# A change to a kernel

A Trainium2 kernel in raw Bass. Each change is traced through the code before it is run; then its result is given, and at the end why.

## The inputs

From the reference program:

~~~python
D_MODEL = 1024
BATCH = 1
SEQ = 512
DEPTH = 1
DEC_BATCH = 1
DEC_SEQ = 256
PAST_LEN = 128
MIX_W = D_MODEL
ATT_W = MIX_W // 2
ATT_HEADS = 4
ATT_V_DIM = ATT_W // ATT_HEADS
ATT_QK_DIM = ATT_V_DIM // 2
ROT_DIM = ATT_QK_DIM // 4
ROPE_THETA = 500000.0
Q_BLOCK = 128
M_W = MIX_W - ATT_W
M_HEADS = 4
M_HEAD_DIM = M_W // M_HEADS
M_CHUNK = 128
CONV_K = 5
N_GATES = 4 * M_HEADS
SPLITS = (ATT_W, ATT_W, ATT_W, M_W, M_W, M_W, M_W, N_GATES)
PROJ_W = sum(SPLITS)
SPLIT_AT = tuple(sum(SPLITS[:j + 1]) for j in range(len(SPLITS) - 1))
PEER_HEADS = 8
PEER_QDIM = 256
PEER_HALF = PEER_QDIM // 2
N_KEYS = 128
N_EXPERTS = N_KEYS * N_KEYS
PEER_TOPK = 16
PEER_BLOCK = 128
PLE_DIM = 256
EPS = 1e-6
kernel_name = "hymba_diffattn_mlstm_peer_encoder"
_drawn_inputs = setup_inputs
def setup_inputs(seed: int = 0) -> dict:
    key = jax.random.key(seed)
    ks = jax.random.split(key, 24)
    f32 = jnp.float32
    nrm = lambda k, shape, scale: jax.random.normal(k, shape, f32) * scale
    gain = lambda k, shape: 1.0 + 0.02 * jax.random.normal(k, shape, f32)
    f_bias = jnp.linspace(3.0, 6.0, M_HEADS, dtype=f32)
    zb = jnp.zeros((M_HEADS,), f32)
    gate_off = jnp.stack([zb, f_bias, zb, f_bias])
    gate_bias = (0.1 * jax.random.normal(ks[6], (DEPTH, 4, M_HEADS), f32) + gate_off).reshape(DEPTH, N_GATES)
    return {
        "x_prompt": nrm(ks[0], (BATCH, SEQ, D_MODEL), 1.0),
        "x_sample": nrm(ks[1], (DEC_BATCH, DEC_SEQ, D_MODEL), 1.0),
        "p_prompt": nrm(ks[2], (DEPTH, BATCH, SEQ, PLE_DIM), 1.0),
        "p_sample": nrm(ks[3], (DEPTH, DEC_BATCH, DEC_SEQ, PLE_DIM), 1.0),
        "norm_mix": gain(ks[4], (DEPTH, D_MODEL)),
        "w_in": nrm(ks[5], (DEPTH, D_MODEL, PROJ_W), D_MODEL ** -0.5),
        "gate_bias": gate_bias,
        "conv_qk": nrm(ks[7], (DEPTH, CONV_K, 2 * M_W), CONV_K ** -0.5),
        "lambda_qk": nrm(ks[8], (DEPTH, 4, ATT_QK_DIM), 0.1),
        "attn_gain": gain(ks[9], (DEPTH, ATT_V_DIM)),
        "mlstm_gain": gain(ks[10], (DEPTH, M_W)),
        "w_out": nrm(ks[11], (DEPTH, MIX_W, D_MODEL), MIX_W ** -0.5),
        "norm_ffn": gain(ks[12], (DEPTH, D_MODEL)),
        "peer_wq": nrm(ks[13], (DEPTH, D_MODEL, PEER_HEADS * PEER_QDIM), D_MODEL ** -0.5),
        "peer_subkeys": nrm(ks[14], (DEPTH, PEER_HEADS, 2, N_KEYS, PEER_HALF), PEER_HALF ** -0.5),
        "peer_u": nrm(ks[15], (DEPTH, N_EXPERTS, D_MODEL), D_MODEL ** -0.5),
        "peer_v": nrm(ks[16], (DEPTH, N_EXPERTS, D_MODEL), PEER_HEADS ** -0.5),
        "norm_ple": gain(ks[17], (DEPTH, D_MODEL)),
        "ple_w_gate": nrm(ks[18], (DEPTH, D_MODEL, D_MODEL), D_MODEL ** -0.5),
        "ple_w_proj": nrm(ks[19], (DEPTH, PLE_DIM, D_MODEL), PLE_DIM ** -0.5),
        "norm_final": gain(ks[20], (D_MODEL,)),
    }
def setup_inputs(seed=0):
    import zlib
    import numpy as np
    out = dict(_drawn_inputs(seed))
    spreads = {}
    factors = {'attn_gain': 9.719,
     'mlstm_gain': 8.529,
     'norm_ffn': 9.068,
     'norm_ple': 64.0,
     'norm_final': 8.674}
    for name, (base, spread) in spreads.items():
        noise = np.random.default_rng([zlib.crc32(name.encode()), seed]).standard_normal(out[name].shape)
        drawn = base * np.exp(spread * noise) if base else spread * noise
        out[name] = __import__('jax').numpy.asarray(drawn.astype(out[name].dtype))
    for name, factor in factors.items():
        out[name] = (out[name] * factor).astype(out[name].dtype)
    return out
~~~

## The kernel

This version passes the check below. Parts that the changes do not touch are left out, as marked.

~~~python
from contextlib import ExitStack
import concourse.bass as bass
from concourse import mybir
ALU = mybir.AluOpType
ACT = mybir.ActivationFunctionType
AX = mybir.AxisListType
F32 = mybir.dt.float32
U32 = mybir.dt.uint32
BF16 = mybir.dt.bfloat16
P = 128
D = 1024
DC = D // P
NT = 6
TOK = NT * P
H = 4
HALF = 8
QK = 64
PH = 8
K16 = 16
NSLOT = PH * K16
# ... lines 21 to 24 left out
NK = 128
NGATE = 16
SCORE_RING = {"B": 2, "A": 4}
FIRST_TILE = {"B": 4, "A": 0}
TILES = {"B": 2, "A": 4}
ORDER = ("B", "A")
SEQS = [(0, 4), (4, 2)]
ND = 4
DTOK = ND * P
TU = 8
# ... lines 35 to 39 left out
NS = 2
URING = 3
BLOCKS = [("mq", 1536), ("mk", 2048), ("mv", 2560), ("mo", 3072), ("aq", 0), ("ak", 512), ("av", 1024)]
GATE0 = 3584
NIN = len(BLOCKS)
PER_SEQ = NIN + 2 + 4
CHOICE_STEPS = 2 * PH + 1 + PH + 4 + 1
NORMS = ("mixB", "mixA", "ffnB", "ffnA", "pleA", "pleB", "finA", "finB")
NORM_TILES = {"mixB": 2, "mixA": 4, "ffnB": 2, "ffnA": 4, "pleA": 4, "pleB": 2, "finA": 4, "finB": 2}
# ... lines 49 to 53 left out
def norms_before(k, event):
    earlier = NORMS[:NORMS.index(k)]
    tiles = sum(NORM_TILES[e] for e in earlier)
    return {"ssq": tiles, "var": tiles, "rstd": tiles, "hn": tiles, "trans": 2 * tiles, "hi": 2 * tiles, "hT": 2 * tiles}[event]
# ... lines 58 to 62 left out
    nt = TILES[s]
# ... lines 64 to 71 left out
    return [steps[len(steps) * i // n:len(steps) * (i + 1) // n] for i in range(n)]
def choice_steps(i):
# ... lines 74 to 80 stand in the diff
    del steps[:n]
    return out
def plan_mixing():
    search, second = SEARCH_FIRST[:], SECOND[:]
# ... lines 85 to 92 stand in the diff
        at["att", m] = take(dots, 1 if m % 2 and m > 2 else 0)
    for g in range(2 * TILES["A"]):
        if g < TILES["A"]:
            at["cat", g] = take(dots, 4 if g < 2 else 0)
        at["out", g] = take(dots, (2, 2, 2, 2, 4, 4, 2, 0)[g])
# ... lines 98 to 100 left out
def dots_at(plan, points):
    return sum(1 for p in points for step in plan[p] if step[0] == "dot")
# ... lines 103 to 117 left out
def plan_up(dots):
    at = [[] for _ in range(NK + 1)]
    sparse = dots[:]
    row = [("row", r // P, r % P) for r in range(NS * NSLOT)]
    cut = sum(1 for d in dots if d[1] == 0)
    sparse = dots[:cut] + [("coef", 0, 0)] + dots[cut:] + [("coef", 1, 0)] + row
    search = choice_steps(2)
# ... lines 125 to 128 left out
    for t in range(ND):
        search = choice_steps(3 + t) if t + 1 < ND else []
        n0 = FIRST + TILE_SLOTS * t
        at[n0] += [("tables", t, 0)]
        for i in range(TILE_SLOTS):
# ... lines 134 to 137 left out
            else:
                at[n0 + i] += take(sparse, 1 + (i % 3 == 2))
        if t + 1 < ND:
            at[n0 + TILE_SLOTS - 1] += [("scale", 3 + t, 0)]
    for n in range(FIRST + ND * TILE_SLOTS, NK - 1):
# ... lines 143 to 149 stand in the diff
UP_PLAN, LEFT = plan_up(LEFT)
TAIL_SHARE = (5, 5, 5, 5, 5, 4, 2, 0)
TAIL_ROWS = sum(TAIL_SHARE)
LAST_ROWS = LEFT[len(LEFT) - TAIL_ROWS:]
TAIL_PLAN = [take(LAST_ROWS, n) for n in TAIL_SHARE]
LEFT = LEFT[:len(LEFT) - TAIL_ROWS]
DOWN_PLAN = [LEFT[len(LEFT) * n // (NK - 2):len(LEFT) * (n + 1) // (NK - 2)] for n in range(NK - 2)] + [[], []]
def hymba_layer(nc, x_a, x_b, pT_a, pT_b, norm_mix, w_in, gate_w, gate_b, conv_w, lambda_qk, attn_gain,
# ... lines 158 to 160 left out
    with ctx:
# ... lines 162 to 167 left out
        def view(at, *dims):
            n = 1
            for d in dims:
                n *= d
            assert at + n <= WORDS, (at, dims)
            v = arena[:, at:at + n]
            if len(dims) == 2:
                return v.rearrange("p (a b) -> p a b", a=dims[0])
            if len(dims) == 3:
                return v.rearrange("p (a b c) -> p a b c", a=dims[0], b=dims[1])
            return v
        def halves(at, n, *dims):
            v = arena[:, at:at + n].bitcast(BF16)
            if len(dims) == 2:
                return v.rearrange("p (a b) -> p a b", a=dims[0])
            if len(dims) == 3:
                return v.rearrange("p (a b c) -> p a b c", a=dims[0], b=dims[1])
            return v
        X_AT, HT_AT, W_AT = 0, NT * D, NT * D + 4096
        PRE_AT = W_AT + 8192
# ... lines 188 to 191 left out
        WS_AT = AV_AT + 2048
# ... lines 193 to 197 left out
        ROW_AT = XN_AT + 2048
        assert ROW_AT + URING * D <= WORDS
# ... lines 200 to 205 stand in the diff
        catT = hT
        pre, aT, mT, att, vm, mo, av, ws = {}, {}, {}, {}, {}, {}, {}, {}
        for s in ORDER:
            nt = TILES[s]
            pre[s] = view(PRE_AT, 2 * H, nt * P + 4)
# ... lines 211 to 217 left out
        hn = view(WS_AT, 2, D)
# ... lines 219 to 236 left out
        sst = {"B": view(ROW_AT + 2560, 2, 2, P), "A": view(WS_AT + 1024, 4, 4, P)}
# ... lines 238 to 244 left out
        hF = {"B": hT["B"], "A": xs}
# ... lines 246 to 255 left out
        vbf = [arena[:, at:at + GRP * D].bitcast(BF16).rearrange("p (a k n) -> p a k n", a=2, k=GRP)
               for at in (UB_AT, PRE_AT)]
        vf = [view(at, GRP, D) for at in (AV_AT, MT_AT)]
        af = [view(at, GRP, DTOK) for at in (NOW_AT, CAND_AT)]
# ... lines 260 to 266 stand in the diff
        wbc3 = view(HT_AT + 3 * D, D)
        yt = view(UB_AT, 4, D)
        pT = view(NOW_AT, 2, TOK)
        wp = view(NOW_AT + 2 * TOK, 2, D)
# ... lines 271 to 333 left out
        topv = peer_tiny(PH, 2, K16)
        topi = peer_tiny(PH, 2, K16, dt=U32)
# ... lines 336 to 349 left out
        dots = peer_tiny(NS, NSLOT)
# ... lines 351 to 355 left out
        ps = ctx.enter_context(nc.psum_tensor("ps", [P, 8, 512], F32))
# ... lines 357 to 362 left out
        w_hi, w_split = sem("w_hi"), sem("w_split")
        w_stored = [sem(f"w_stored{i}") for i in range(2)]
        N = {e: sem(f"norm_{e}") for e in ("ssq", "var", "rstd", "hn", "trans", "hi", "hT")}
# ... lines 366 to 372 left out
        Q = {s: {n: once[n] if n in ONCE else sem(f"{n}_{s}") for n in MIXER} for s in ORDER}
# ... lines 374 to 376 left out
        score_out = {s: [sem(f"score_out{i}_{s}") for i in range(SCORE_RING[s])] for s in ORDER}
        now_ready, chosen = sem("now_ready"), sem("chosen")
# ... lines 379 to 401 left out
        def x_rows(t):
            src = x_a if t < 4 else x_b
            r = (t if t < 4 else t - 4) * P
# ... lines 405 to 411 stand in the diff
        v_blocks = peer_v.rearrange("(a b) d -> a b d", b=NK)
        def w_source(n):
            if n >= 2 * PER_SEQ:
                i = n - 2 * PER_SEQ
                return ple_w_gate[:, 512 * i:512 * i + 512]
            i = n % PER_SEQ
            if i < NIN:
                c = BLOCKS[i][1]
                return w_in[:, c:c + 512]
            if i < NIN + 2:
# ... lines 422 to 427 stand in the diff
            s, i = ORDER[n // PER_SEQ], n % PER_SEQ
            if i < NIN:
                return Q[s]["proj_done"], proj_end(s, i)
            if i < NIN + 2:
# ... lines 432 to 436 left out
        def _(sp):
            def load_raw(n, part):
# ... lines 439 to 453 stand in the diff
            load_x(4)
            sp.dma_start(wbc, row_of(norm_mix)).then_inc(wbc_ready, 16)
            load_x(5)
            sp.dma_start(gw_raw.rearrange("p (c k n) -> p c k n", c=DC, k=2), gate_w.rearrange("(c p) k n -> p c k n", p=P)).then_inc(gw_ready, 16)
# ... lines 458 to 473 left out
            sp.wait_ge(N["hn"], norms_before("mixA", "hn") + 4)
            sp.dma_start(lq, lambda_qk.rearrange("(o a) b -> o a b", o=1).to_broadcast([P, 4, QK])).then_inc(lam_ready, 16)
            for s in ORDER:
                nt = TILES[s]
                first = w_index(s, 0)
                if s == "B":
                    load_raw(3, 1)
                    for n in range(4, NIN + 3):
                        load_raw(n, 0)
                        store_block(n - 2)
                        load_raw(n, 1)
                    load_raw(NIN + 3, 0)
# ... lines 486 to 492 stand in the diff
                    sp.wait_ge(Q[s]["bc_done"], ONCE["bc_done"] + H)
# ... lines 494 to 501 left out
                    sp.wait_ge(Q[s]["out_done"], 2 * nt)
# ... lines 503 to 514 stand in the diff
            def load_v(h):
                if h >= 4:
# ... lines 517 to 528 left out
            for n in range(NK):
                if n == EARLY_V:
                    sp.wait_ge(Q["A"]["ps_copied"], 2 * PH)
                    for i in range(4):
                        sp.wait_ge(score_out["A"][i], 16 * PH // 2)
# ... lines 534 to 576 left out
        def _(pool):
# ... lines 578 to 598 left out
            def masks(s, h, j):
                n, nt = TILES[s] * h + j, TILES[s]
                for d in range(2):
                    pool.wait_ge(Q[s]["w_exp"], 2 * n + d + 1)
                    w = ws[s][:, d, j, j * P:(j + 1) * P]
                    sign = 1 if d == 0 else -1
# ... lines 605 to 615 stand in the diff
                if k == 0 and r < NS * NSLOT:
                    pool.wait_ge(idx_ready, i + 1)
                if free:
                    pool.wait_ge(row_used, free)
                g.indirect_dma_start(out=u_rows[place], out_offset=None, in_=peer_u if r < NS * NSLOT else peer_v,
                                     in_offset=bass.IndirectOffsetOnAxis(ap=idx[:, i, k:k + 1], axis=0),
                                     ).then_inc(row_ready[place], 16)
            pads("B")
            for slot in SLOTS["B"]:
                for kind, h, j in slot:
                    if kind == "weights":
                        masks("B", h, j)
# ... lines 628 to 639 stand in the diff
                        masks("A", h, j)
                while sent < EARLY and (PLACES[sent][1] == 0 or slot_of[PLACES[sent][1] - 1] < i):
                    gather(sent)
                    sent += 1
            for r in range(sent, EARLY):
                gather(r)
            pool.wait_ge(Q["A"]["num_done"], H * TILES["A"])
# ... lines 647 to 650 left out
            sent = done + 2
            for q in range(2 * PH):
                pool.wait_ge(Q["A"]["ps_copied"], q + 1)
# ... lines 654 to 660 left out
        def _(pe):
            def norm_transposes(k, tiles, out_of):
                for i, t in enumerate(tiles):
                    pe.wait_ge(N["hn"], norms_before(k, "hn") + i + 1)
                    for half in range(2):
                        n = 2 * i + half
                        if n >= 2:
                            pe.wait_ge(N["hT"], norms_before(k, "hT") + n - 1)
                        src = out_of[:, i % 2]
# ... lines 670 to 672 left out
                        mm.then_inc(N["trans"], 1)
            def contract(out, lhs, rhs, n=DC):
                for c in range(n):
                    mm = nc.tensor.matmul(out, lhs(c), rhs(c), start=(c == 0), stop=(c == n - 1))
                return mm
# ... lines 678 to 684 left out
            def contract3(out, lhs, rhs, block=None, lo=0, hi=DC):
                for c in range(lo, hi):
                    if block is not None:
                        wait_block(block, c)
                    for a, b in PASSES:
                        mm = nc.tensor.matmul(out, lhs(a, c), rhs(b, c), start=(c == 0 and a + b == 0),
                                              stop=(c == DC - 1 and a == 1))
                return mm
# ... lines 693 to 957 left out
            for k, tiles in (("pleA", range(4)), ("pleB", range(4, NT))):
                norm_transposes(k, tiles, hn2)
                pe.wait_ge(N["hT"], norms_before(k, "hT") + 2 * len(tiles))
                pe.wait_ge(ple_ready, 48)
                for i in range(2):
                    n = 2 * PER_SEQ + i
                    wait_block(n)
                    for t in tiles:
# ... lines 966 to 972 stand in the diff
        def _(act):
            a = nc.scalar
            def norm(k, tiles, scratch, loaded=0, ready=None):
                def root(i):
                    act.wait_ge(N["var"], norms_before(k, "var") + i + 1)
                    c = slice(tiles[i], tiles[i] + 1)
                    a.activation(rstd[:, c], var[:, c], ACT.Sqrt).then_inc(N["rstd"], 1)
                for i, t in enumerate(tiles):
# ... lines 981 to 984 left out
                    if i >= 1:
                        act.wait_ge(N["ssq"], norms_before(k, "ssq") + i)
                    a.activation(scratch, X[:, t], ACT.Square, accum_out=ssq[:, t:t + 1]).then_inc(N["ssq"], 1)
# ... lines 988 to 1001 stand in the diff
                if n == NIN:
                    act.wait_ge(consts_ready, 16 * 4)
                    act.wait_ge(lam_done, 1)
                for part in range(2):
                    b = 2 * n + part
# ... lines 1007 to 1023 stand in the diff
                for f in range(4 if name in ("mq", "mk") else nt):
                    act.wait_ge(q["proj_done"], grp + 1)
                    src = ps[:, 2 + grp % 4, :]
                    if name in ("mq", "mk"):
                        c = f + (4 if name == "mk" else 0)
                        a.activation(pre[s][:, c, 2:2 + nt * P], src[:, 0:nt * P], ACT.Copy).then_inc(q["proj_copied"], 1)
                    elif name == "mv":
                        a.activation(vm[s][:, f, :, 0:P], src.rearrange("p (h e) -> p h e", h=H), ACT.Copy).then_inc(q["proj_copied"], 1)
                    else:
                        a.activation(mo[s][:, f], src, ACT.Sigmoid).then_inc(q["proj_copied"], 1)
                    grp += 1
                return grp
            def forget(s):
                q = Q[s]
                act.wait_ge(q["gate_abs"], ONCE["gate_abs"] * (s == "A") + 1)
                a.activation(gates[s]["e"], gates[s]["e"], ACT.Exp, scale=-1.0).then_inc(q["gate_exp"], 1)
                act.wait_ge(q["gate_exp"], ONCE["gate_exp"] * (s == "A") + 1)
                a.activation(gates[s]["e"], gates[s]["e"], ACT.Ln, bias=1.0).then_inc(q["gate_ln"], 1)
            def columns(s):
                q, t0, nt = Q[s], FIRST_TILE[s], TILES[s]
# ... lines 1044 to 1047 left out
                a.activation(acol[:, t0:t0 + nt].rearrange("p t n -> p (t n)"), ps[:, 6, 0:nt * 36], ACT.Copy).then_inc(q["cols_done"], 1)
                a.activation(floor[:, t0:t0 + nt].rearrange("p t n -> p (t n)"), ps[:, 7, 0:nt * 36], ACT.Exp, scale=-1.0).then_inc(q["cols_done"], 1)
                act.wait_ge(q["cols_done"], ONCE["cols_done"] * (s == "A") + 2)
            def mixing_slots(s, fill):
                q, t0, nt = Q[s], FIRST_TILE[s], TILES[s]
                def mlstm_exps(h, j):
# ... lines 1054 to 1056 left out
                    for d in range(2):
                        lo, hi = (j * P, nt * P) if d == 0 else (0, (j + 1) * P)
                        src = ps[:, 2 * d, lo:hi] if s == "A" else ps[:, 1, 256 * d + lo:256 * d + hi]
                        r = 32 * d + h
                        a.activation(ws[s][:, d, j, lo:hi], src, ACT.Exp, bias=acol[:, t0 + j, r:r + 1]).then_inc(q["w_exp"], 1)
                def qk_copy(u):
                    act.wait_ge(q["qk_trans"], u + 1)
                    t, part = u % nt, u // nt
                    a.activation(aT[s][:, H * part:H * part + H, t * P:(t + 1) * P],
                                 ps[:, 5, :].rearrange("p (c n) -> p c n", c=4), ACT.Copy).then_inc(q["qk_copied"], 1)
                for slot, between in enumerate(SLOTS[s]):
# ... lines 1068 to 1073 left out
                    src = ps[:, 6 + grp % 2, :]
# ... lines 1075 to 1087 left out
            def attend(s):
                q, t0, nt = Q[s], FIRST_TILE[s], TILES[s]
# ... lines 1090 to 1105 left out
                def take_att(m):
# ... lines 1107 to 1113 left out
                    a.activation(junk_sq, ps[:, 6 + m % 2, 0:P], ACT.Square, scale=r0, accum_out=ass_[:, col:col + 1]).then_inc(q["att_done"], 1)
# ... lines 1115 to 1121 left out
            def mix_out(s):
                q, t0, nt = Q[s], FIRST_TILE[s], TILES[s]
# ... lines 1124 to 1127 left out
                for t in range(nt):
                    for k in range(2):
                        act.wait_ge(q["ctrans"], ONCE["ctrans"] * (s == "A") + 2 * t + k + 1)
                        a.activation(catT[s][:, 0, H * k:H * k + H, t * P:(t + 1) * P],
                                     ps[:, 6 * (t % 2) + k, :].rearrange("p (c n) -> p c n", c=4), ACT.Copy).then_inc(q["cat_hi"], 1)
                if s == "B":
                    cast_w(NIN + 2)
            def queries(s):
                q, t0, nt = Q[s], FIRST_TILE[s], TILES[s]
                k = "ffn" + s
                def take_scores(h):
                    act.wait_ge(q["ps_done"], ONCE["ps_done"] * (s == "A") + h + 1)
# ... lines 1140 to 1145 stand in the diff
                        act.wait_ge(q["ps_copied"], h + 1)
                        act.dma_start(scr_s[0:4, :, h].rearrange("t p n -> p t n"), sst[s][:, h % ring],
                                      ).then_inc(score_out[s][h % ring], 16)
                norm(k, range(t0, t0 + nt), junk, ready=(q["out_added"], nt + 1, 1))
# ... lines 1150 to 1152 left out
                for h in range(2 * PH):
# ... lines 1154 to 1156 left out
                    elif h == 0:
                        act.wait_ge(subk_ready, 16 * (1 + ORDER.index(s)))
                    a.activation(qT[s][:, h % 2], ps[:, 2 + h % 2, 0:nt * P], ACT.Copy).then_inc(q["pq_copied"], 1)
                    if h >= 1:
# ... lines 1161 to 1166 stand in the diff
                take_scores(2 * PH - 1)
            def cast_u(n):
                act.wait_ge(u_ready[n % 4], 16 * (n // 4 + 1))
                if n < 2:
                    act.wait_ge(row_used, WIDE)
                if n >= 4:
# ... lines 1173 to 1184 stand in the diff
                    if kind == "cand" and i + 1 < NT and i != 1:
                        load_scores(i + 1)
                    elif kind == "shift":
                        act.wait_ge(best_ready, i + 1)
                        a.activation(gate, bestv.rearrange("p a b -> p (a b)"), ACT.Exp).then_inc(gate_e, 1)
                    elif kind == "coef":
                        act.wait_ge(dots_done, i + 1)
                        a.activation(coef[:, i], dots[:, i], ACT.Gelu).then_inc(coef_gelu, 1)
# ... lines 1193 to 1196 left out
            a.activation(gw[:, 0].rearrange("p c k n -> p (c k n)"), gw_raw, ACT.Copy).then_inc(gw_split, 1)
# ... lines 1198 to 1212 left out
            cast_w(5)
            mixing_slots("B", nothing)
            attend("B")
# ... lines 1216 to 1222 stand in the diff
                if i == 0:
# ... lines 1224 to 1235 stand in the diff
            queries("A")
            for t in range(2 * PH):
                background(MIX_PLAN["wq", t])
# ... lines 1239 to 1245 left out
            def evacuate(u):
# ... lines 1247 to 1250 left out
                for b in range(2):
                    at = TU * (u % 4) + 4 * b
                    ins = a.activation(gst[p % 2][:, :, at:at + 4].rearrange("p k t -> p t k"),
                                       ps[:, 2 + 2 * (u % 2) + b, :].rearrange("p (t k) -> p t k", t=4), ACT.Copy)
                ins.then_inc(g_evac, 1)
# ... lines 1256 to 1258 left out
            act.wait_ge(N["hT"], norms_before("pleA", "hT"))
# ... lines 1260 to 1270 left out
            def cast_v(n):
# ... lines 1272 to 1276 left out
                a.activation(vbf[b][:, 0, k], vf[b][:, k], ACT.Copy).then_inc(vh_done, 1)
            def cast_product(n):
                b, k = n // GRP % 2, n % GRP
                act.wait_ge(weighed, n + 1)
                a.activation(abf[b][:, 0, k], af[b][:, k], ACT.Copy).then_inc(ah_done, 1)
# ... lines 1282 to 1290 left out
            def gates_of(lo, hi):
                for g in range(lo, hi):
                    act.wait_ge(pg_done, g + 1)
                    if g >= 2:
# ... lines 1295 to 1306 stand in the diff
            norm("finB", range(4, NT), junk2, ready=(pp_used, 11, 1))
        @block.vector
        def _(dve):
            v = nc.vector
            steps = [0]
            def link(ins):
                steps[0] += 1
                ins.then_inc(dve_step, 1)
                dve.wait_ge(dve_step, steps[0])
            def variance(k, tiles, i):
                c = slice(tiles[i], tiles[i] + 1)
                dve.wait_ge(N["ssq"], norms_before(k, "ssq") + i + 1)
                link(v.tensor_scalar(var[:, c], ssq[:, c], 1.0 / D, EPS, ALU.mult, ALU.add))
                v.reciprocal(var[:, c], var[:, c]).then_inc(N["var"], 1)
            def scaled(k, tiles, i, gain, loads, into):
                t = tiles[i]
                dve.wait_ge(N["rstd"], norms_before(k, "rstd") + i + 1)
# ... lines 1324 to 1327 left out
                if k == "pleB":
                    dve.wait_ge(N["trans"], norms_before("pleA", "trans") + 2 * (i + 3))
                elif k == "finB":
                    dve.wait_ge(y_out[0], 16 * 4)
                elif k != "finA" and i >= 2:
                    dve.wait_ge(N["trans"], norms_before(k, "trans") + 2 * (i - 1))
                elif k == "mixA":
                    dve.wait_ge(N["trans"], norms_before("mixB", "trans") + 2 * (i + 1))
# ... lines 1336 to 1345 stand in the diff
                for part in range(2):
                    b = 2 * n + part
                    dve.wait_ge(w_hi, b + 1)
                    if NIN <= n < NIN + 2:
                        for c in range(4):
                            ins = v.scalar_tensor_tensor(Ws[n % 2][:, 1, 4 * part + c], raw[b % 3][:, c],
# ... lines 1352 to 1359 stand in the diff
                for i in range(ahead):
                    variance(k, tiles, i)
                for i in range(len(tiles) + 1):
                    if i + ahead < len(tiles):
                        variance(k, tiles, i + ahead)
                    if i >= 1:
# ... lines 1366 to 1376 stand in the diff
                                    ALU.add).then_inc(q["gates_copied"], 1)
                dve.wait_ge(q["gates_copied"], ONCE["gates_copied"] * (s == "A") + 2)
                v.scalar_tensor_tensor(gates[s]["e"], gates[s]["f"], -1.0, gates[s]["f"], ALU.mult, ALU.max).then_inc(q["gate_abs"], 1)
            def convolve(s, c):
# ... lines 1381 to 1383 left out
                for k in range(5):
                    w = convw[:, c, k:k + 1]
                    if k == 0:
                        ins = v.tensor_scalar(dst, pre[s][:, c, 0:n], w, None, ALU.mult)
                    else:
                        ins = v.scalar_tensor_tensor(dst, pre[s][:, c, k:k + n], w, dst, ALU.mult, ALU.add)
                    if k < 4:
                        link(ins)
                ins.then_inc(q["conv_done"], 1)
# ... lines 1393 to 1403 left out
            KSCALE = float(P) ** -0.5
            def mixing_slots(s, fill):
                q, t0, nt = Q[s], FIRST_TILE[s], TILES[s]
# ... lines 1407 to 1420 left out
                def mlstm_weights(h, j):
# ... lines 1422 to 1424 left out
                    for d in range(2):
                        lo, hi = (j * P, nt * P) if d == 0 else (0, (j + 1) * P)
                        w = ws[s][:, d, j, lo:hi]
                        ins = v.scalar_tensor_tensor(w, ps[:, 3, lo:hi], KSCALE, w, ALU.mult, ALU.mult)
# ... lines 1429 to 1484 left out
            def mix_out(s, fill):
                q, t0, nt = Q[s], FIRST_TILE[s], TILES[s]
# ... lines 1487 to 1500 left out
                def low_cat(t):
                    for k in range(2):
                        dve.wait_ge(q["cat_hi"], ONCE["cat_hi"] * (s == "A") + 2 * t + k + 1)
                        at = (slice(None), slice(H * k, H * k + H), slice(t * P, (t + 1) * P))
                        v.tensor_tensor(catT[s][:, 1][at], ps[:, 6 * (t % 2) + k, :].rearrange("p (c n) -> p c n", c=4),
                                        catT[s][:, 0][at], ALU.subtract).then_inc(q["cat_done"], 1)
# ... lines 1507 to 1526 left out
            def split_u(n):
                dve.wait_ge(uh_done, n + 1)
                x = uf[:, n % 4].rearrange("p (c n) -> p c n", c=DC)
                v.tensor_tensor(ul[n % 4], x, uh[n % 4], ALU.subtract).then_inc(u_split, 1)
            def queries(s, fill):
                q, t0, nt = Q[s], FIRST_TILE[s], TILES[s]
                k = "ffn" + s
                tiles = range(t0, t0 + nt)
                variance(k, tiles, nt - 1)
                for i in range(nt - 2, nt):
                    scaled(k, tiles, i, wbc, 2 + ORDER.index(s), norm_out[k])
                    if i >= 2:
                        low_parts(k, i - 2)
# ... lines 1540 to 1550 stand in the diff
                link(v.max(vals[:, 0:8], x))
                v.max_index(inds[:, 0:8], vals[:, 0:8], x)
                link(v.match_replace(x, vals[:, 0:8], x, NEG))
                link(v.max(vals[:, 8:16], x))
                return v.max_index(inds[:, 8:16], vals[:, 8:16], x)
            def background(plan):
# ... lines 1557 to 1569 stand in the diff
                                        topv[:, :, 0, 0:4].unsqueeze(3).to_broadcast([P, PH, 4, K16]),
                                        topv[:, :, 1].unsqueeze(2).to_broadcast([P, PH, 4, K16]), ALU.add)
                        link(v.tensor_tensor(cand[:, :, 4 * K16:NCAND].rearrange("p h (i j) -> p h i j", j=4),
                                             topv[:, :, 0, 4:K16].unsqueeze(3).to_broadcast([P, PH, K16 - 4, 4]),
# ... lines 1574 to 1578 left out
                    elif kind == "look":
                        half, e = ((0, e1), (1, e2))[k // 2]
# ... lines 1581 to 1608 left out
                    elif kind == "scale":
# ... lines 1610 to 1613 left out
                        into = gate_of[:, i].rearrange("p (h n) -> p h n", h=PH) if i < NS else g3
# ... lines 1615 to 1647 left out
            def fill(point, n):
                background(MIX_PLAN[point, n])
# ... lines 1650 to 1788 left out
        for kind in range(2):
# ... lines 1790 to 1792 left out
    half = np.arange(0, 2 * HALF, 2, dtype=np.float32) / np.float32(2 * HALF)
# ... lines 1794 to 1818 left out
~~~

## The check

Each version is built for the chip and then run in the instruction-level simulator with its race detector on. The run must end, and the outputs must be finite and agree with the reference within bounds. A version can fail by a data race, a semaphore race, a deadlock, NaN or inf, wrong values, a read of memory that it has not written, or a refusal by the build. The simulator fills memory that was never written with NaN and refuses most reads of bytes that still belong to an earlier tile.

## Change 1, to the kernel above

~~~diff
--- before.py
+++ after.py
@@ -74,7 +74,7 @@
     return ([("keys", i, q) for q in range(2 * PH)] + [("cand", i, 0)] + [("best", i, h) for h in range(PH)]
             + [("look", i, k) for k in range(4)] + [("shift", i, 0)])
 SECOND = choice_steps(1)
-SEARCH_FIRST = choice_steps(0) + [("scale", 0, 0)]
+SEARCH_FIRST = choice_steps(0)[2 * PH:] + [("scale", 0, 0)]
 DOTS = [("dot", r // P, r % P) for r in range(NS * NSLOT)]
 def take(steps, n):
     out = steps[:n]
@@ -85,8 +85,8 @@
     dots = DOTS[:]
     at = {}
     for c in range(2 * H):
-        at["conv", c] = take(search, 2 if c else 0)
-    at["middle", 0] = take(search, len(search))
+        at["conv", c] = take(search, 2)
+    at["middle", 0] = take(dots, 6)
     for i in range(3 * TILES["A"]):
         at["slot", i] = take(dots, 2)
     for m in range(H * TILES["A"]):
@@ -143,7 +143,7 @@
         at[n] += take(sparse, 3)
     return at, sparse
 MIX_PLAN, LEFT = plan_mixing()
-EARLY = dots_at(MIX_PLAN, [("slot", i) for i in range(3 * TILES["A"])])
+EARLY = dots_at(MIX_PLAN, [("middle", 0)] + [("slot", i) for i in range(3 * TILES["A"])])
 LATER = [("att", m) for m in range(H * TILES["A"])] + [("cat", t) for t in range(TILES["A"])] + [("out", g) for g in range(2 * TILES["A"])]
 WIDE = EARLY + dots_at(MIX_PLAN, LATER + [("wq", q) for q in range(12)])
 PLACES = row_places(EARLY, WIDE)
@@ -200,6 +200,8 @@
         X = view(X_AT, NT, D)
         W = view(W_AT, 2, DC, 512)
         Ws = [halves(W_AT + b * 4096, 4096, 2, DC, 512) for b in range(2)]
+        Xs = halves(X_AT, 4096, 2, DC, 512)
+        Ws_of = lambda n: Ws[n % 2] if n < PER_SEQ else Xs
         raw = [view(at, 4, 512) for at in (PRE_AT + 2 * H * 260, MT_AT + 2048, CAND_AT)]
         gw_raw = view(AV_AT + 1024, DC * 2 * 36)
         hT = {"B": halves(NOW_AT, 2 * P * DC, 2, DC, 2 * P), "A": halves(HT_AT, 4 * P * DC, 2, DC, 4 * P)}
@@ -260,7 +262,7 @@
         abf = [arena[:, at:at + GRP * DTOK].bitcast(BF16).rearrange("p (a k n) -> p a k n", a=2, k=GRP)
                for at in (XN_AT, WS_AT + 2048 + 1024)]
         assert AV_AT + GRP * D <= WS_AT + 2048 and WS_AT + 2048 + 1024 + GRP * DTOK <= SEL_AT
-        hT_all = view(PRE_AT, DC, TOK)
+        hT_all = halves(PRE_AT, DC * TOK, 2, DC, TOK)
         hn2 = view(HT_AT, 2, D)
         junk2 = view(HT_AT + 2 * D, D)
         wbc2 = view(WS_AT + 2048, D)
@@ -405,7 +407,7 @@
             return src[r:r + P, :]
         def row_of(w):
             return w.rearrange("(a n) -> a n", a=1).to_broadcast([P, D])
-        scr_w = nc.dram_tensor("scr_w", (PER_SEQ, P, DC * 512), F32, kind="Internal").ap()
+        scr_w = nc.dram_tensor("scr_w", (PER_SEQ + 2, P, DC * 512), F32, kind="Internal").ap()
         scr_s = nc.dram_tensor("scr_scores", (NT, P, 2 * PH, P), F32, kind="Internal").ap()
         scr_a = nc.dram_tensor("scr_gelu", (NK, P, DTOK), F32, kind="Internal").ap()
         scr_g = nc.dram_tensor("scr_gates", (PARTS, P, NK, PART), F32, kind="Internal").ap()
@@ -422,6 +424,8 @@
                 return w_out[:, 512 * (i - NIN):512 * (i - NIN) + 512]
             i -= NIN + 2
             return peer_wq[:, 512 * i:512 * i + 512]
+        def raw_source(n):
+            return w_source(n if n < PER_SEQ else n + PER_SEQ)
         def w_index(s, i):
             return PER_SEQ * ORDER.index(s) + i
         def block_read(n):
@@ -439,15 +443,15 @@
                 b = 2 * n + part
                 if b >= 3:
                     sp.wait_ge(w_split, b - 2)
-                sp.dma_start(raw[b % 3], w_source(n).rearrange("(c p) n -> p c n", p=P)[:, 4 * part:4 * part + 4],
+                sp.dma_start(raw[b % 3], raw_source(n).rearrange("(c p) n -> p c n", p=P)[:, 4 * part:4 * part + 4],
                              ).then_inc(raw_ready[b % 3], 16)
             def store_block(n):
                 sp.wait_ge(w_split, 2 * (n + 1))
-                sp.dma_start(scr_w[n], W[:, n % 2].rearrange("p c n -> p (c n)")).then_inc(w_stored[n % 2], 16)
+                src = W[:, n % 2].rearrange("p c n -> p (c n)") if n < PER_SEQ else view(X_AT, 4096)
+                sp.dma_start(scr_w[n], src).then_inc(w_stored[n % 2], 16)
             def load_block(n):
                 sp.wait_ge(*block_read(n - 2))
-                src = scr_w[n - PER_SEQ].rearrange("p (c n) -> p c n", c=DC) if n < 2 * PER_SEQ else \
-                    w_source(n).rearrange("(c p) n -> p c n", p=P)
+                src = scr_w[n - PER_SEQ].rearrange("p (c n) -> p c n", c=DC)
                 sp.dma_start(W[:, n % 2], src).then_inc(w_ready[n % 2], 16)
             def load_x(t):
                 sp.dma_start(X[:, t], x_rows(t)).then_inc(x_ready[t], 16)
@@ -486,7 +490,7 @@
                     store_block(NIN + 1)
                 else:
                     for i in range(2):
-                        sp.wait_ge(w_stored[i], 16 * ((PER_SEQ + 1 - i) // 2))
+                        sp.wait_ge(w_stored[i], 16 * ((PER_SEQ + 3 - i) // 2))
                     for n in range(first, first + NIN + 2):
                         load_block(n)
                 if s == "A":
@@ -503,12 +507,12 @@
                 sp.dma_start(subk[s], subkeysT).then_inc(subk_ready, 16)
                 if s == "B":
                     load_raw(NIN + 3, 1)
-                    for n in range(NIN + 4, PER_SEQ):
+                    for n in range(NIN + 4, PER_SEQ + 2):
                         load_raw(n, 0)
                         store_block(n - 2)
                         load_raw(n, 1)
-                    store_block(PER_SEQ - 2)
-                    store_block(PER_SEQ - 1)
+                    store_block(PER_SEQ)
+                    store_block(PER_SEQ + 1)
                 else:
                     for n in range(first + NIN + 2, first + PER_SEQ):
                         load_block(n)
@@ -605,11 +609,9 @@
                     g.affine_select(out=w, in_=w, compare_op=ALU.is_ge, fill=0.0, base=0,
                                     pattern=[[sign, P]], channel_multiplier=-sign).then_inc(Q[s]["w_mask"], 1)
             def scores_out(s):
-                t0, nt = FIRST_TILE[s], TILES[s]
                 for q in range(2 * PH):
                     pool.wait_ge(Q[s]["ps_copied"], q + 1)
-                    pool.dma_start(scr_s[t0:t0 + nt, :, q].rearrange("t p n -> p t n"), sst[s][:, q % 2],
-                                   ).then_inc(score_out[s][q % 2], 16)
+                    pool.dma_start(scr_s[5, :, q], sst[s][:, q % 2, 1]).then_inc(score_out[s][q % 2], 16)
             def gather(r):
                 place, free, _ = PLACES[r]
                 i, k = divmod(r % (NS * NSLOT), NSLOT)
@@ -628,12 +630,14 @@
             pool.wait_ge(Q["B"]["att_mm"], 2 * H)
             pool.wait_ge(Q["B"]["num_done"], 2 * H)
             scores_out("B")
-            pool.wait_ge(w_split, 2 * PER_SEQ)
+            pool.wait_ge(w_split, 2 * (PER_SEQ + 2))
             pads("A")
             for i in range(2):
                 pool.wait_ge(score_out["B"][i], 16 * PH)
-            slot_of = [i for i in range(3 * TILES["A"]) for step in MIX_PLAN["slot", i] if step[0] == "dot"]
-            sent = 0
+            slot_of = [-1] * 6 + [i for i in range(3 * TILES["A"]) for step in MIX_PLAN["slot", i] if step[0] == "dot"]
+            for r in range(6):
+                gather(r)
+            sent = 6
             for i, slot in enumerate(SLOTS["A"]):
                 for kind, h, j in slot:
                     if kind == "weights":
@@ -966,7 +970,8 @@
                         g = 2 * tiles[0] + len(tiles) * i + t - tiles[0]
                         if g >= 2:
                             pe.wait_ge(pp_used, g - 1)
-                        contract(ps[:, 2 + 2 * (g % 2), :], lambda c: hT_all[:, c, t * P:(t + 1) * P], lambda c: W[:, n % 2, c, :])
+                        contract3(ps[:, 2 + 2 * (g % 2), :], lambda a, c: hT_all[:, a, c, t * P:(t + 1) * P],
+                                  lambda b, c: Ws[n % 2][:, b, c, :])
                         contract(ps[:, 3 + 2 * (g % 2), :], lambda c: pT[:, c, t * P:(t + 1) * P],
                                  lambda c: wp[:, c, 512 * i:512 * i + 512], 2).then_inc(pg_done, 1)
         @block.scalar
@@ -988,14 +993,18 @@
                     if i >= 1:
                         root(i - 1)
                 root(len(tiles) - 1)
-            def norm_halves(k, n, into):
+            def norm_halves(k, n, into, first=0):
                 for i in range(2 * n):
-                    t, half = i // 2, i % 2
+                    t, half = first + i // 2, i % 2
                     act.wait_ge(N["trans"], norms_before(k, "trans") + i + 1)
                     a.activation(into[:, 0, 4 * half:4 * half + 4, t * P:(t + 1) * P],
                                  ps[:, half, :].rearrange("p (c n) -> p c n", c=4), ACT.Copy).then_inc(N["hi"], 1)
             def cast_w(n):
-                if n >= 2:
+                if n == PER_SEQ:
+                    act.wait_ge(N["hn"], norms_before("mixA", "hn") + 4)
+                elif n > PER_SEQ:
+                    act.wait_ge(w_stored[PER_SEQ % 2], 16 * (PER_SEQ // 2 + 1))
+                elif n >= 2:
                     act.wait_ge(*block_read(n - 2))
                     act.wait_ge(w_stored[n % 2], 16 * (n // 2))
                 out_proj = NIN <= n < NIN + 2
@@ -1007,17 +1016,11 @@
                     act.wait_ge(raw_ready[b % 3], 16 * (b // 3 + 1))
                     if out_proj:
                         for c in range(4):
-                            ins = a.activation(Ws[n % 2][:, 0, 4 * part + c], raw[b % 3][:, c], ACT.Copy,
+                            ins = a.activation(Ws_of(n)[:, 0, 4 * part + c], raw[b % 3][:, c], ACT.Copy,
                                                scale=again08 if part == 0 else mgain[:, c:c + 1])
                     else:
-                        ins = a.activation(Ws[n % 2][:, 0, 4 * part:4 * part + 4], raw[b % 3], ACT.Copy)
+                        ins = a.activation(Ws_of(n)[:, 0, 4 * part:4 * part + 4], raw[b % 3], ACT.Copy)
                     ins.then_inc(w_hi, 1)
-            def norm_copies(k, n, into, first=0):
-                for i in range(2 * n):
-                    t, half = first + i // 2, i % 2
-                    act.wait_ge(N["trans"], norms_before(k, "trans") + i + 1)
-                    a.activation(into[:, 4 * half:4 * half + 4, t * P:(t + 1) * P],
-                                 ps[:, half, :].rearrange("p (c n) -> p c n", c=4), ACT.Copy).then_inc(N["hT"], 1)
             def take_projection(s, i, grp):
                 q, nt = Q[s], TILES[s]
                 name = BLOCKS[i][0]
@@ -1140,6 +1143,8 @@
                     ring = SCORE_RING[s]
                     if h >= ring:
                         act.wait_ge(score_out[s][h % ring], 16 * (h // ring))
+                        if s == "B":
+                            act.wait_ge(chosen, h - 1)
                     a.activation(sst[s][:, h % ring], ps[:, 6 + h % 2, 0:nt * P].rearrange("p (t n) -> p t n", t=nt),
                                  ACT.Copy).then_inc(q["ps_copied"], 1)
                     if s == "A":
@@ -1161,6 +1166,8 @@
                         take_scores(h - 1)
                     if s == "B" and h in (3, 7):
                         cast_w(NIN + 4 + h // 4)
+                    if s == "B" and h in (9, 13):
+                        cast_w(PER_SEQ + h // 12)
                     if h == 2 * PH - 2 and s == "A":
                         for n in range(2):
                             cast_u(n)
@@ -1173,12 +1180,11 @@
                     act.wait_ge(up_done, n - 3)
                 a.activation(uh[n % 4], uf[:, n % 4].rearrange("p (c n) -> p c n", c=DC), ACT.Copy).then_inc(uh_done, 1)
             def load_scores(i):
-                if i == 0 or i == 2:
-                    s = "B" if i == 0 else "A"
+                if i == 1 or i == 2:
+                    s = "B" if i == 1 else "A"
                     for k in range(SCORE_RING[s]):
                         act.wait_ge(score_out[s][k], 16 * 2 * PH // SCORE_RING[s])
-                if i:
-                    act.wait_ge(chosen, i)
+                act.wait_ge(chosen, 2 * PH - 1 + i)
                 act.dma_start(now, scr_s[TOPK_TILE[i]].rearrange("p q n -> p (q n)")).then_inc(now_ready, 16)
             def background(steps):
                 for kind, i, k in steps:
@@ -1216,7 +1222,6 @@
             act.wait_ge(consts_ready, 16 * 4)
             mix_out("B")
             queries("B")
-            load_scores(0)
             grp = 0
             for i in range(2):
                 grp = take_projection("A", i, grp)
@@ -1224,12 +1229,9 @@
                     forget("A")
             for c in range(2 * H):
                 background(MIX_PLAN["conv", c])
-            early = len(MIX_PLAN["middle", 0]) // 2
             grp = take_projection("A", 2, grp)
-            background(MIX_PLAN["middle", 0][:early])
             columns("A")
             grp = take_projection("A", 3, grp)
-            background(MIX_PLAN["middle", 0][early:])
             mixing_slots("A", lambda point, n: background(MIX_PLAN[point, n]))
             attend("A")
             mix_out("A")
@@ -1295,12 +1297,12 @@
                         act.wait_ge(pp_used, g - 1)
                     a.activation(sig[:, g % 2], ps[:, 2 + 2 * (g % 2), :], ACT.Sigmoid).then_inc(pg_sig, 1)
             norm("pleA", range(4), junk2, ready=(x_done, 1, 1))
-            norm_copies("pleA", 4, hT_all)
+            norm_halves("pleA", 4, hT_all)
             gates_of(0, 7)
             act.wait_ge(row_used, 2 * NS * NSLOT)
             norm("pleB", range(4, NT), junk2)
             gates_of(7, 8)
-            norm_copies("pleB", 2, hT_all, 4)
+            norm_halves("pleB", 2, hT_all, 4)
             act.wait_ge(pp_used, 8)
             norm("finA", range(4), junk2)
             gates_of(8, 12)
@@ -1336,10 +1338,11 @@
                 v.scalar_tensor_tensor(into[:, t % 4 if k in ("finA", "finB") else i % 2], X[:, t], rstd[:, t:t + 1], gain,
                                        ALU.mult, ALU.mult).then_inc(y_ready if k in ("finA", "finB") else N["hn"], 1)
             def low_parts(k, i):
-                into = {"mixB": hT["B"], "mixA": hT["A"], "ffnB": hF["B"], "ffnA": hF["A"]}[k]
+                into = {"mixB": hT["B"], "mixA": hT["A"], "ffnB": hF["B"], "ffnA": hF["A"]}.get(k, hT_all)
+                t = i + (4 if k == "pleB" else 0)
                 for half in range(2):
                     dve.wait_ge(N["hi"], norms_before(k, "hi") + 2 * i + half + 1)
-                    at = (slice(None), slice(4 * half, 4 * half + 4), slice(i * P, (i + 1) * P))
+                    at = (slice(None), slice(4 * half, 4 * half + 4), slice(t * P, (t + 1) * P))
                     v.tensor_tensor(into[:, 1][at], ps[:, half, :].rearrange("p (c n) -> p c n", c=4), into[:, 0][at],
                                     ALU.subtract).then_inc(N["hT"], 1)
             def split_w(n):
@@ -1352,8 +1355,8 @@
                                                          again08 if part == 0 else mgain[:, c:c + 1],
                                                          Ws[n % 2][:, 0, 4 * part + c], ALU.mult, ALU.subtract)
                     else:
-                        ins = v.tensor_tensor(Ws[n % 2][:, 1, 4 * part:4 * part + 4], raw[b % 3],
-                                              Ws[n % 2][:, 0, 4 * part:4 * part + 4], ALU.subtract)
+                        ins = v.tensor_tensor(Ws_of(n)[:, 1, 4 * part:4 * part + 4], raw[b % 3],
+                                              Ws_of(n)[:, 0, 4 * part:4 * part + 4], ALU.subtract)
                     ins.then_inc(w_split, 1)
             def norm(k, tiles, gain, loads, into):
                 ahead = len(tiles) if k == "mixA" else 0
@@ -1366,11 +1369,18 @@
                         scaled(k, tiles, i - 1, gain, loads, into)
                     if i >= 2 and k == "mixA":
                         low_parts(k, i - 2)
-                if k == "mixA":
+                    if i >= 3 and k == "pleA":
+                        low_parts(k, i - 3)
+                if k in ("pleA", "pleB"):
+                    low_parts(k, len(tiles) - 2)
+                if k in ("mixA", "pleA", "pleB"):
                     low_parts(k, len(tiles) - 1)
             def gate_rows(s):
                 q = Q[s]
                 dve.wait_ge(gw_ready, 32)
+                if s == "A":
+                    for i in range(2):
+                        dve.wait_ge(w_stored[i], 16 * ((PER_SEQ + 3 - i) // 2))
                 for kind, name in enumerate(("i", "f")):
                     dve.wait_ge(q["gates_done"], ONCE["gates_done"] * (s == "A") + kind + 1)
                     v.tensor_scalar(gates[s][name], ps[0:36, 2 + kind, 0:TILES[s] * P], gb[0:36, kind:kind + 1], None,
@@ -1540,11 +1550,17 @@
                 for i in range(nt - 2, nt):
                     low_parts(k, i)
                 if s == "B":
-                    for n in range(NIN + 3, PER_SEQ):
-                        split_w(n)
-                for h in range(2 * PH):
-                    fill("wq", h)
-                if s == "A":
+                    split_w(NIN + 3)
+                    for h in range(2 * PH):
+                        if h in (3, 7):
+                            split_w(NIN + 4 + h // 4)
+                        if h in (9, 13):
+                            split_w(PER_SEQ + h // 12)
+                        dve.wait_ge(q["ps_copied"], h + 1)
+                        top16(topv[:, h // 2, h % 2], topi[:, h // 2, h % 2], sst["B"][:, h % 2, 0]).then_inc(chosen, 1)
+                else:
+                    for h in range(2 * PH):
+                        fill("wq", h)
                     for n in range(2):
                         split_u(n)
             def top16(vals, inds, x):
@@ -1557,13 +1573,13 @@
                 for kind, i, k in plan:
                     if kind == "keys":
                         if k == 0:
-                            dve.wait_ge(now_ready, 16 * (i + 1))
+                            dve.wait_ge(now_ready, 16 * i)
                         h, half = divmod(k, 2)
                         last = top16(topv[:, h, half], topi[:, h, half], now[:, k * P:(k + 1) * P])
                         if k == 2 * PH - 1:
                             last.then_inc(chosen, 1)
                     elif kind == "cand":
-                        dve.wait_ge(chosen, i + 1)
+                        dve.wait_ge(chosen, 2 * PH + i)
                         link(v.tensor_copy(topb.rearrange("p h a r u -> p (h a r) u"),
                                            topi.rearrange("p h a r -> p (h a r)").unsqueeze(2).to_broadcast([P, PH * 2 * K16, 2])))
                         v.tensor_tensor(cand[:, :, 0:4 * K16].rearrange("p h (i j) -> p h i j", i=4),
~~~

### Trace

1. The diff, hunk by hunk.
- `SEARCH_FIRST` drops the 16 "keys" steps. Each "conv" point takes 2 search steps, and "middle" takes 6 dots. `EARLY` counts "middle".
- `Xs`/`Ws_of` place blocks 13 and 14 at `X_AT`. `hT_all` becomes bf16 halves. `scr_w` gains two blocks, with `raw_source`, `store_block` and `load_block` to match.
- The `w_stored` wait grows to `(PER_SEQ + 3 - i) // 2`, and the SP loop runs to block 14.
- `scores_out` stores only B's second tile. Pool waits `w_split` 30 and gathers six rows early.
- The PLE gate product uses `contract3`. `norm_copies` gives way to `norm_halves` plus DVE `low_parts`.
- `cast_w` gains waits for 13 and 14. `take_scores` waits `chosen` in B, and `load_scores` is renumbered.
- The middle backgrounds on ACT go. `gate_rows("A")` waits on `w_stored`.
- DVE `queries("B")` interleaves `split_w` with `top16` on `sst`. The `now_ready` and `chosen` numbers shift.

2. Plan. The search list has 1 + 8 + 4 + 1 + 1 = 15 steps, and 8 × 2 = 16 takes empty it. "cand" falls in conv 0, "shift" (index 13) in conv 6, and "scale" in conv 7. The dots are 6 in middle and 24 in slots, so `EARLY` = 30. `slot_of` has 6 + 24 = 30 entries, so every early index is covered.

3. Raw loads. `PER_SEQ` = 13. `raw_source(13)` = `w_source(26)`, which is the PLE gate at i = 0; 14 maps to 27. The SP loop n = 11..14 stores 9, 10, 11, 12, and then 13 and 14 follow. `load_raw(14, 1)` has b = 29 and waits `w_split` 27, after block 13's first split. `store_block(13)` waits 28 and `store_block(14)` waits 30. No store needs a later load.

4. ACT casts. h = 9 gives 13 + 0 and h = 13 gives 13 + 1. `cast_w(14)` waits `w_stored[1]` at 16 × 7 = 112. The odd blocks 1, 3, ..., 13 are seven, so block 13 has left `Xs` before 14 is cast over it. The wait names the full count, as the Trainium skill's DMA page requires before all data can be taken as landed. `Xs` covers words 0..4095, which is `X[:, 0:4]`; B's tiles 4 and 5 stay.

5. Could ACT and DVE wait on each other in B?
- At h = 3 ACT runs `take_scores(2)`, which needs `chosen` 1, then `cast_w(11)`. DVE has finished head 2 from `ps_copied` 3 and enters `split_w(11)`.
- At h = 7, ACT copies head 6 before `cast_w(12)`.
- At h = 9, ACT copies head 8 before casting 13, while DVE reaches `split_w(13)` after `top16` of head 8.
- At h = 13, `cast_w(14)` needs block 13's split, which DVE did at its h = 9. `take_scores(15)` needs `chosen` 14, from head 13.
No cycle appears.

6. Is the score ring safe? `sst["B"][:, h % 2]` is rewritten after `score_out` 16·(h // 2) and `chosen` ≥ h - 1, so both the DMA of head h-2 and its `top16` have ended. `match_replace` writes tile 0 of the slot while the DMA reads tile 1, which is disjoint. Both DMA sides are [128, 128]. `TOPK_TILE` is left out, so its entries cannot be checked; `SEQS` and the naming do not contradict 4 then 5.

7. `chosen` counts. B gives 16. `load_scores(1)` waits 16, and both `score_out` semaphores reach 16 × 8 = 128. `keys` i = 1 waits `now_ready` 16 and ends at 17, and `cand` i = 1 waits 17. `load_scores(2)` waits 17. `now` is loaded after all B scores are copied, so PE is finished with `hF["B"]` at `NOW_AT`.

8. Raw buffers against A. `raw[0]` overlaps `pre["A"]`; its last use is b = 27, block 13. ACT's wait for block 13's store orders the split of b = 27 before `take_projection("A", 0)`. `raw[2]` at `CAND_AT` last holds b = 29; DVE's `w_stored` wait in `gate_rows("A")`, for block 14's store after `w_split` 30, orders its split before it writes `cand`. Pool pads A after `w_split` 30. `raw[1]` lies in the MT area, and the same `w_stored` wait in `gate_rows("A")` orders DVE's split of it before its own convolution.

9. Is anything in A written at `X_AT` while block 14 is leaving? `gate_rows("A")` waits 128 on `w_stored[0]` and 112 on `w_stored[1]`: even blocks 8, odd 7. ACT may earlier write only `pre["A"]`, and `forget("A")` waits for DVE. SP waits for the same totals before any A load. The reload of the A residual and the full occupancy of `X_AT` in B are left out. The printed `N["hn"]` wait covers the last printed reader, the mixA normalisation.

10. Early gathers. r = 0 waits `idx_ready` 1, which follows B's top-16 work, so row 2's overlap with `sst["B"]` at `ROW_AT + 2560` is past. B's DMAs are also waited. If the ring is `URING` = 3, r = 3..5 need `row_used` 1..3, which the middle dots give without needing masks. In slot 0, rows 6..8 need `row_used` up to 6, all middle dots. Pool has padded A before these waits, so the convolutions can proceed. `row_places` itself is left out.

11. PLE halves. `hT_all` takes 8 × 768 = 6144 words, or 12288 bf16 = 2 × 8 × 768, the old footprint. `hi` and `hT` before pleA are both 2 × 12 = 24, matching the four earlier norms. DVE for pleA:
- i = 3: `variance(3)`, `scaled(2)`, `low_parts(0)`
- i = 4: `scaled(3)` waits trans +4; PE's n = 2 and 3 need `hT` +1 and +2, which `low_parts(0)` gave
- `low_parts(1)`, then 2 and 3 after the loop
ACT finishes `root(3)` once `variance(3)` is done, then runs `norm_halves`. This closes.

12. pleB. DVE now waits `hi` for pleB inside `norm`, and ACT reaches those copies only after `gates_of(7, 8)`, which needs `pp_used` 6. The number of products DVE finishes before its pleB norm is left out. ACT's own split `gates_of(0, 7)` fits six or seven, and nothing printed shows fewer. PE transposes after gate product 7, with the same need of 6.

13. Product operands. `lhs` is bf16 [128, 128] and `rhs` is bf16 [128, 512], one bank of fp32 output. `load_block(26)` and `(27)` read `scr_w[13]` and `[14]`, stored as packed halves into `W[:, 0]` and `W[:, 1]`, and `Ws[n % 2]` views the same bytes. `start` falls once at c = 0 with the high-high pass. The dropped low-low term is tiny even with a gain of 64.

14. Weighing. Every printed count agrees. The riskiest new access is the cast into `X[:, 0:4]` and its later reuse, closed by the `N["hn"]` wait and by the 128/112 `w_stored` waits in `gate_rows` and SP. The residual doubts are the DVE product order around pleB and unseen users of `chosen` or `X_AT`. The forecast is a pass.

Verdict before the run: it passes the check (chance of passing: 74 in 100).

### Result

The version passed the check.

## Why change 1 passed

A near version deadlocked:

~~~text
DeadlockException: Deadlock detected!
simulate(): machine quiescent with 37 timeline(s) still parked — deadlock:
  core 0 I-14230: parked on SemWait { wait: SyncWait { sync_type: semaphore, id: 128, ant_name: Some("norm_hT"), wait_mode: sem_ge_imm, wait_value: Some(25), wait_reg: None }, receive_overhead_ns: 29 }
  core 0 I-17469: parked on SemWait { wait: SyncWait { sync_type: semaphore, id: 123, ant_name: Some("norm_var"), wait_mode: sem_ge_imm, wait_value: Some(16), wait_reg: None }, receive_overhead_ns: 8 }
[cut]
~~~

From that version to this one:

~~~diff
--- before.py
+++ after.py
@@ -1368,6 +1368,10 @@
                     if i >= 1:
                         scaled(k, tiles, i - 1, gain, loads, into)
-                    if i >= 2 and k in ("mixA", "pleA", "pleB"):
+                    if i >= 2 and k == "mixA":
                         low_parts(k, i - 2)
+                    if i >= 3 and k == "pleA":
+                        low_parts(k, i - 3)
+                if k in ("pleA", "pleB"):
+                    low_parts(k, len(tiles) - 2)
                 if k in ("mixA", "pleA", "pleB"):
                     low_parts(k, len(tiles) - 1)
~~~

The easiest place to break was the new DVE work in the pleA norm, where four tiles pass between three engines. ACT runs `norm_halves("pleA", ...)` only after all of `norm("pleA", ...)`. That call ends in `root(len(tiles) - 1)`, which waits `N["var"]` at 12 + 3 + 1 = 16. The sixteenth increment comes from `variance(3)`, in DVE's loop at i = 3.

The near version ran `low_parts(k, i - 2)` for pleA, so `low_parts(0)` stood at i = 2, ahead of `variance(3)`. It waits `N["hi"]` at 25, which ACT gives only after `root(3)`. The message shows `norm_var` parked at 16, ACT's `root(3)`. It also shows `norm_hT` at 25, PE's n = 2 transpose, which needs the first `low_parts(0)` increment. DVE's own parked wait is in the cut part; it is likely `norm_hi` at 25.

The passing line is `if i >= 3 and k == "pleA": low_parts(k, i - 3)`. It follows `variance(3)` and still precedes `scaled(3)`, which waits `trans` 28. PE reaches 28 only with `hT` 25 and 26, both from `low_parts(0)`. Delaying all low parts until after the loop would close another cycle (not run). mixA is safe at `i - 2` because `ahead = len(tiles)` issues every variance first. The deciding rule, in-order waits in each engine's stream, comes from the code and the message.

On a chip. No chip run of this version is shown, and a pass in the simulator leaves that open.

The trace in hindsight. The forecast was right. Step 11 decided it: it put `variance(3)` before `low_parts(0)`, and `low_parts(0)` before the `scaled(3)` wait that depends on it. The near version broke the first of these two orders; it kept the second. Step 14 ranked the cast into `X[:, 0:4]` as riskiest; the near run points at the pleA order instead, which step 11 had already closed. Steps 6, 9, 10 and 12 rested partly on left-out lines: `TOPK_TILE`, the A residual reload, `row_places`, and the number of DVE products before pleB. Step 13 took the content of `PASSES` without its printed definition. The pass settles these in the simulator only, including the doubts about pleB order and unseen users of `chosen` and `X_AT`.

To carry over. When a split step moves onto an engine that also computes the norm's variances, check that it first waits only after every variance the other engine needs before its copies. Check too that it comes before any scaling step that waits for transposes which depend on it.
